# B-head meta-token scores computed from a zero-padded two-component key tile built on GpSimd, using one PSUM bank

A Trainium2 kernel in raw Bass, reviewed for correctness before it was run.

## The reference

~~~python
import math
import jax, jax.numpy as jnp
from jax import lax
import numpy as np
D_MODEL = 1024
BATCH = 1
SEQ = 1024
DEPTH = 2
N_META = 16
BLOCK = 128
PAD = BLOCK - N_META
WINDOW = 128
ROPE_THETA = 10000.0
HEAD_DIM = 64
A_HEADS = 4
A_KV_HEADS = 2
A_WIDTH = A_HEADS * HEAD_DIM
B_HEADS = 4
B_QK_DIM = HEAD_DIM
B_V_DIM = 2 * HEAD_DIM
B_WIDTH = B_HEADS * B_V_DIM
C_HEADS = 4
C_DK = HEAD_DIM
C_DV = HEAD_DIM
C_WIDTH = C_HEADS * C_DV
C_CHUNK = 16
D_MIX = A_WIDTH + B_WIDTH + C_WIDTH
IN_SPLITS = (A_WIDTH, A_KV_HEADS * HEAD_DIM, A_KV_HEADS * HEAD_DIM, A_WIDTH,
             2 * B_HEADS * B_QK_DIM, 2 * B_HEADS * B_QK_DIM, B_WIDTH, B_WIDTH,
             C_HEADS * C_DK, C_WIDTH, C_HEADS * C_DK, C_HEADS * C_DK, C_WIDTH)
N_IN = sum(IN_SPLITS)
ALPHA = (2 * DEPTH) ** 0.25
BETA = (8 * DEPTH) ** -0.25
LN_EPS = 1e-5
RMS_EPS = 1e-6
NEG = -1e30
F_MIN = 1e-30
kernel_name = "hymba_style_bidir_hybrid_block"
def layer_norm(x, g, b):
    xf = x.astype(jnp.float32)
    mu = jnp.mean(xf, axis=-1, keepdims=True)
    var = jnp.mean(jnp.square(xf - mu), axis=-1, keepdims=True)
    y = (xf - mu) * lax.rsqrt(var + LN_EPS) * g.astype(jnp.float32) + b.astype(jnp.float32)
    return y.astype(x.dtype)
def rms_norm(x, w):
    xf = x.astype(jnp.float32)
    return xf * lax.rsqrt(jnp.mean(jnp.square(xf), axis=-1, keepdims=True) + RMS_EPS) * w.astype(jnp.float32)
def rope_tables(lp):
    pos = (jnp.arange(lp) - PAD).astype(jnp.float32)
    inv = ROPE_THETA ** (-jnp.arange(0, HEAD_DIM, 2, dtype=jnp.float32) / HEAD_DIM)
    ang = pos[:, None] * inv[None, :]
    return jnp.cos(ang)[:, None, :], jnp.sin(ang)[:, None, :]
def rotary(x, cos, sin):
    xf = x.astype(jnp.float32)
    x1, x2 = jnp.split(xf, 2, axis=-1)
    return jnp.concatenate([x1 * cos - x2 * sin, x2 * cos + x1 * sin], axis=-1).astype(x.dtype)
def window_gqa(q, k, v, sink):
    bsz, lp = q.shape[:2]
    nb = lp // BLOCK
    grp = A_HEADS // A_KV_HEADS
    qb = q.reshape(bsz, nb, BLOCK, A_KV_HEADS, grp, HEAD_DIM)
    def band(t):
        tb = t.reshape(bsz, nb, BLOCK, A_KV_HEADS, HEAD_DIM)
        tp = jnp.pad(tb, ((0, 0), (1, 1), (0, 0), (0, 0), (0, 0)))
        return jnp.concatenate([tp[:, :-2], tp[:, 1:-1], tp[:, 2:]], axis=2)
    k_band, v_band = band(k), band(v)
    k_meta, v_meta = k[:, PAD:PAD + N_META], v[:, PAD:PAD + N_META]
    scale = HEAD_DIM ** -0.5
    s_band = jnp.einsum('bnqhgd,bnkhd->bnhgqk', qb, k_band).astype(jnp.float32) * scale
    s_meta = jnp.einsum('bnqhgd,bmhd->bnhgqm', qb, k_meta).astype(jnp.float32) * scale
    blk = jnp.arange(nb)[:, None]
    q_pos = blk * BLOCK + jnp.arange(BLOCK)[None, :]
    k_pos = (blk - 1) * BLOCK + jnp.arange(3 * BLOCK)[None, :]
    kp = k_pos[:, None, :]
    ok = (jnp.abs(q_pos[:, :, None] - kp) <= WINDOW) & (kp >= PAD + N_META) & (kp < lp)
    s_band = jnp.where(ok[None, :, None, None], s_band, NEG)
    sink_logit = jnp.broadcast_to(sink.astype(jnp.float32).reshape(1, 1, A_KV_HEADS, grp, 1, 1),
                                  s_meta.shape[:-1] + (1,))
    p = jax.nn.softmax(jnp.concatenate([sink_logit, s_meta, s_band], axis=-1), axis=-1).astype(v.dtype)
    out = (jnp.einsum('bnhgqm,bmhd->bnqhgd', p[..., 1:1 + N_META], v_meta)
           + jnp.einsum('bnhgqk,bnkhd->bnqhgd', p[..., 1 + N_META:], v_band))
    return out.reshape(bsz, lp, A_HEADS, HEAD_DIM)
def diff_attention(q, k, v, lam, key_ok):
    bsz, lp = q.shape[:2]
    nb = lp // BLOCK
    qb = q.reshape(bsz, nb, BLOCK, B_HEADS, 2, B_QK_DIM).swapaxes(0, 1)
    scale = B_QK_DIM ** -0.5
    def attend(q_blk):
        s = jnp.einsum('bqhcd,bkhcd->bhcqk', q_blk, k).astype(jnp.float32) * scale
        s = jnp.where(key_ok, s, NEG)
        p = jax.nn.softmax(s, axis=-1)
        a = p[:, :, 0] - lam * p[:, :, 1]
        return jnp.einsum('bhqk,bkhv->bqhv', a.astype(v.dtype), v)
    out = lax.map(attend, qb)
    return out.swapaxes(0, 1).reshape(bsz, lp, B_HEADS, B_V_DIM)
def hgrn2_chunked(q, k, v, logf):
    bsz, lp, nh, dk = q.shape
    dv = v.shape[-1]
    n = lp // C_CHUNK
    q, k, v, logf = (t.reshape(bsz, n, C_CHUNK, nh, t.shape[-1]) for t in (q, k, v, logf))
    b = jnp.cumsum(logf, axis=2)
    incl = jnp.tril(jnp.ones((C_CHUNK, C_CHUNK), dtype=bool))
    diff = b[:, :, :, None] - b[:, :, None, :]
    decay = jnp.exp(jnp.where(incl[None, None, :, :, None, None], diff, NEG))
    scores = jnp.einsum('bnthk,bnshk,bntshk->bnhts', q, k, decay)
    intra = jnp.einsum('bnhts,bnshv->bnthv', scores, v)
    b_last = b[:, :, -1]
    u = jnp.einsum('bnshk,bnshv->bnhkv', k * jnp.exp(b_last[:, :, None] - b), v)
    d_chunk = jnp.exp(b_last)
    def step(s, inp):
        dc, uc = inp
        return dc[..., None] * s + uc, s
    s0 = jnp.zeros((bsz, nh, dk, dv), jnp.float32)
    _, s_prev = lax.scan(step, s0, (d_chunk.swapaxes(0, 1), u.swapaxes(0, 1)))
    s_prev = s_prev.swapaxes(0, 1)
    inter = jnp.einsum('bnthk,bnhkv->bnthv', q * jnp.exp(b), s_prev)
    return (intra + inter).reshape(bsz, lp, nh, dv)
def mixer_layer(x, w_in, w_out, sink, lam_params, subln_w, lb, c_norm_w, lam_init, cos, sin, valid):
    bsz, seq_len, _ = x.shape
    lp = seq_len + PAD
    dt = x.dtype
    h = jnp.pad(x @ w_in, ((0, 0), (PAD, 0), (0, 0)))
    idx = [int(i) for i in np.cumsum(IN_SPLITS)[:-1]]
    (qa, ka, va, ga, qb, kb, vb, gb, qc, ic, zf, zb, gc) = jnp.split(h, idx, axis=-1)
    qa = rotary(qa.reshape(bsz, lp, A_HEADS, HEAD_DIM), cos, sin)
    ka = rotary(ka.reshape(bsz, lp, A_KV_HEADS, HEAD_DIM), cos, sin)
    va = va.reshape(bsz, lp, A_KV_HEADS, HEAD_DIM)
    ya = window_gqa(qa, ka, va, sink).reshape(bsz, lp, A_WIDTH) * jax.nn.silu(ga)
    qb = rotary(qb.reshape(bsz, lp, 2 * B_HEADS, B_QK_DIM), cos, sin).reshape(bsz, lp, B_HEADS, 2, B_QK_DIM)
    kb = rotary(kb.reshape(bsz, lp, 2 * B_HEADS, B_QK_DIM), cos, sin).reshape(bsz, lp, B_HEADS, 2, B_QK_DIM)
    vb = vb.reshape(bsz, lp, B_HEADS, B_V_DIM)
    lp32 = lam_params.astype(jnp.float32)
    lam = jnp.exp(jnp.sum(lp32[0] * lp32[1])) - jnp.exp(jnp.sum(lp32[2] * lp32[3])) + lam_init
    ob = diff_attention(qb, kb, vb, lam, valid)
    ob = rms_norm(ob, subln_w.reshape(B_HEADS, B_V_DIM)) * (1.0 - lam_init)
    yb = ob.reshape(bsz, lp, B_WIDTH).astype(dt) * jax.nn.silu(gb)
    qc = jax.nn.silu(qc).reshape(bsz, lp, C_HEADS, C_DK).astype(jnp.float32)
    ic = ic.reshape(bsz, lp, C_HEADS, C_DV).astype(jnp.float32)
    lb_h = lb.reshape(C_HEADS, C_DK)
    vmask = valid[None, :, None, None]
    def gates(z):
        z = z.reshape(bsz, lp, C_HEADS, C_DK).astype(jnp.float32)
        f = lb_h + (1.0 - lb_h) * jax.nn.sigmoid(z)
        logf = jnp.log(jnp.maximum(f, F_MIN))
        kk = (1.0 - lb_h) * jax.nn.sigmoid(-z)
        return jnp.where(vmask, kk, 0.0), jnp.where(vmask, logf, 0.0)
    k_f, logf_f = gates(zf)
    k_b, logf_b = gates(zb)
    y_f = hgrn2_chunked(qc, k_f, ic, logf_f)
    flip = lambda t: jnp.flip(t, axis=1)
    y_b = flip(hgrn2_chunked(flip(qc), flip(k_b), flip(ic), flip(logf_b)))
    oc = rms_norm(y_f + y_b, c_norm_w.reshape(C_HEADS, C_DV))
    yc = oc.reshape(bsz, lp, C_WIDTH).astype(dt) * jax.nn.silu(gc)
    y = jnp.concatenate([ya, yb, yc], axis=-1)[:, PAD:]
    return y @ w_out
def setup_inputs(seed: int = 0) -> dict:
    key = jax.random.key(seed)
    ks = jax.random.split(key, 14)
    nrm = jax.random.normal
    return {
        "x": nrm(ks[0], (BATCH, SEQ, D_MODEL), jnp.float32),
        "meta": nrm(ks[1], (N_META, D_MODEL), jnp.float32),
        "emb_ln_g": 1.0 + 0.02 * nrm(ks[2], (D_MODEL,), jnp.float32),
        "emb_ln_b": 0.02 * nrm(ks[3], (D_MODEL,), jnp.float32),
        "w_in": nrm(ks[4], (DEPTH, D_MODEL, N_IN), jnp.float32) * D_MODEL ** -0.5,
        "w_out": nrm(ks[5], (DEPTH, D_MIX, D_MODEL), jnp.float32) * (D_MIX ** -0.5) * BETA,
        "a_sink": 0.5 * nrm(ks[6], (DEPTH, A_HEADS), jnp.float32),
        "b_lam": 0.1 * nrm(ks[7], (DEPTH, 4, B_QK_DIM), jnp.float32),
        "b_subln_w": 1.0 + 0.02 * nrm(ks[8], (DEPTH, B_WIDTH), jnp.float32),
        "c_lb_logits": 0.5 * nrm(ks[9], (DEPTH, C_HEADS * C_DK), jnp.float32),
        "c_norm_w": 1.0 + 0.02 * nrm(ks[10], (DEPTH, C_WIDTH), jnp.float32),
        "ln_g": 1.0 + 0.02 * nrm(ks[11], (DEPTH, D_MODEL), jnp.float32),
        "ln_b": 0.02 * nrm(ks[12], (DEPTH, D_MODEL), jnp.float32),
    }
def reference(x, meta, emb_ln_g, emb_ln_b, w_in, w_out, a_sink, b_lam, b_subln_w, c_lb_logits, c_norm_w, ln_g, ln_b):
    bsz = x.shape[0]
    h = jnp.concatenate([jnp.broadcast_to(meta[None].astype(x.dtype), (bsz, N_META, D_MODEL)), x], axis=1)
    h = layer_norm(h, emb_ln_g, emb_ln_b)
    lp = h.shape[1] + PAD
    cos, sin = rope_tables(lp)
    valid = jnp.arange(lp) >= PAD
    p_lb = jax.nn.softmax(c_lb_logits.astype(jnp.float32), axis=0)
    lb_all = jnp.cumsum(p_lb, axis=0) - p_lb[0:1]
    for l in range(DEPTH):
        lam_init = 0.8 - 0.6 * math.exp(-0.3 * l)
        y = mixer_layer(h, w_in[l], w_out[l], a_sink[l], b_lam[l], b_subln_w[l], lb_all[l], c_norm_w[l],
                        lam_init, cos, sin, valid)
        h = layer_norm(ALPHA * h + y, ln_g[l], ln_b[l])
    return h[:, N_META:]
_drawn_inputs = setup_inputs
def setup_inputs(seed=0):
    import zlib
    import numpy as np
    out = dict(_drawn_inputs(seed))
    spreads = {}
    factors = {'meta': 3.306,
     'a_sink': 64.0,
     'b_subln_w': 23.769,
     'c_lb_logits': 6.551,
     'c_norm_w': 25.026}
    for name, (base, spread) in spreads.items():
        noise = np.random.default_rng([zlib.crc32(name.encode()), seed]).standard_normal(out[name].shape)
        drawn = base * np.exp(spread * noise) if base else spread * noise
        out[name] = __import__('jax').numpy.asarray(drawn.astype(out[name].dtype))
    for name, factor in factors.items():
        out[name] = (out[name] * factor).astype(out[name].dtype)
    return out
~~~

## The kernel before

This version passed the check below.

Parts that the change does not touch are left out, as marked.

~~~python
from contextlib import ExitStack
import numpy as np
import concourse.bass as bass
from concourse import mybir
ALU = mybir.AluOpType
ACT = mybir.ActivationFunctionType
F32 = mybir.dt.float32
F32R = mybir.dt.float32r
I32 = mybir.dt.int32
AX = mybir.AxisListType
P = 128
DM = 1024
DEPTH = 2
META = 16
HD = 64
REAL = 8
TILES = REAL + 1
MT = REAL
TOK = REAL * P + META
KT = DM // P
CW = 256
W_LOADS = 2
W_PIECES = 4
PIECE = KT // W_PIECES
SCALE = HD ** -0.5
ALPHA = (2 * DEPTH) ** 0.25
LN_EPS, RMS_EPS, NEG = 1e-5, 1e-6, -1e30
G_MAX = 1e19
LAM_INIT = [0.8 - 0.6 * float(np.exp(-0.3 * l)) for l in range(DEPTH)]
QA, KA, VA, GA, QB, KB, VB, GB, QC, IC, ZF, ZB, GC = (
    0, 256, 384, 512, 768, 1280, 1792, 2304, 2816, 3072, 3328, 3584, 3840)
LEVELS = 8
HALF = [0] + [2 ** (i - 1) for i in range(1, LEVELS)]
SPAN = [(0, 4 * P), (4 * P, TOK)]
# ... lines 35 to 37 left out
SEG_N = [TOK if h <= META else REAL * P for h in (1, 2, 4, 8, 16, 32, 64, 128)]
SEG_LEN = [n // h for n, h in zip(SEG_N, (1, 2, 4, 8, 16, 32, 64, 128))]
SEG_AT = [sum(SEG_LEN[:i]) for i in range(8)]
SEG_ALL = sum(SEG_LEN)
GROUPS = ["C0", "C1", "A", "B0", "B1", "B2", "B3"]
B_HEADS = ["B0", "B1", "B2", "B3"]
Y_COL = {"A": 0, "B0": 256, "B1": 384, "B2": 512, "B3": 640, "C0": 768, "C1": 896}
Y_WIDTH = {g: 256 if g == "A" else 128 for g in GROUPS}
Y_SLOTS = 4
Y_LAG = 3
H_LAG = 4
GE_SLOTS = 3
def rows(t):
    return META if t == MT else P
def q_tiles(l):
    return TILES if l < DEPTH - 1 else REAL
def cols(t):
    return slice(t * P, t * P + rows(t))
def numbered(keys):
    return {k: i + 1 for i, k in enumerate(keys)}
def chunk_list():
# ... lines 59 to 76 left out
CHUNKS = [(l, *c) for l in range(DEPTH) for c in chunk_list()]
CHUNK = {(l, g, name): i for i, (l, g, name, _) in enumerate(CHUNKS)}
T_PIECES = [(0, 348), (348, 346), (694, 346)]
T_TILES = [2, 5, 8]
BESIDE = {("B2", "qk"): "B0", ("B3", "qk"): "B1", ("O", 0): "B2", ("O", 1): "B3"}
# ... lines 82 to 108 left out
FILL = {g: fills(g) for g in ("C0", "C1")}
PLACES = ["pre"] + [("lev", i) for i in range(2 * LEVELS)] + [("u", i) for i in range(TILES)] + ["st"] \
# ... lines 111 to 120 left out
START_AFTER = [[] for _ in range(TILES + 1)]
# ... lines 122 to 137 left out
LEVEL_STEPS = [(lev, half) for lev in range(LEVELS) for half in range(2)]
# ... lines 139 to 155 left out
def bank_plan():
# ... lines 157 to 165 left out
    for l in range(DEPTH):
# ... lines 167 to 198 left out
        n = q_tiles(l)
        for t in range(n):
            if t + 1 < n:
                add(("qT", l, "A", t + 1), 7)
            for h in range(4):
                add(("pT", l, "A", t, h), 6 + h % 2)
                if t + 1 < n:
                    add(("s", l, "A", t + 1, h), 2 + h)
            if t + 2 < n:
                add(("unit", l, "A", "q", t + 2), 1)
            add(("unit", l, "A", "g", t), 1)
            add(("o", l, "A", t), 0)
        for x in range(TILES):
            add(("unit", l, "B0", "qk", x), x % 2)
            add(("qkT", l, "B0", x), 6)
        for c in range(2):
            add(("meta", l, "B0", c), 6 + c)
            add(("s", l, "B0", 0, c), 2 + 2 * c)
        for g, nx in b_passes(l):
            for t, made, before in b_steps(l, nx):
                if b_step(l, g, t, 1):
                    for c in range(2):
                        add(("s", l, *b_step(l, g, t, 1), c), 2 + 2 * c)
                add(("aT", l, g, t, 0), 0)
                add(("aT", l, g, t, 1), 1)
                for x in before:
                    add(("qkT", l, nx, x), 6)
                for x in made:
                    add(("unit", l, nx, "qk", x), 7)
                add(("aT", l, g, t, 2), 6)
                add(("o", l, g, t), 0)
                if nx and t == n - 2:
                    for c in range(2):
                        add(("meta", l, nx, c), 6 + c)
                if not nx and t >= Y_LAG:
                    transposed("y", l, t - Y_LAG, (7, 6))
        for t in range(n - Y_LAG, n):
            transposed("y", l, t, (7, 6))
        for c in range(DM // CW):
            for t in units(l, "O", c):
                add(("unit", l, "O", c, t), t % 2)
        if l < DEPTH - 1:
            for t in range(TILES - H_LAG + 1):
                transposed("h", l + 1, t, h_banks(t))
    return plan
BANK = bank_plan()
HT = [("h", 0, TILES)] + [x for l in range(DEPTH) for x in
                          [("y", l, q_tiles(l))] + ([("h", l + 1, TILES)] if l < DEPTH - 1 else [])]
T_SPLIT = numbered([(w, l, t, j) for w, l, n in HT for t in range(n) for j in range(2)])
NORM = numbered([("I", t) for t in range(TILES)] + [(l, t) for l in range(DEPTH) for t in range(q_tiles(l))])
HEADS_IN = [(l, g, x, t) for l in range(DEPTH) for g, x in [("A", "kv"), ("A", "q")] + [(h, "qk") for h in B_HEADS]
            for t in units(l, g, x)]
ROPE = numbered(HEADS_IN)
QK_HI = numbered(HEADS_IN)
Y_OUT = numbered([(l, g, t) for l in range(DEPTH) for g in GROUPS for t in range(q_tiles(l))])
LEVEL = numbered([(l, g, lev, half) for l in range(DEPTH) for g in ("C0", "C1")
                  for lev in range(1, LEVELS) for half in range(2)])
SEG = numbered([(l, g, lev, half) for l in range(DEPTH) for g in ("C0", "C1")
                for lev in range(LEVELS + 1) for half in range(2)])
C_PAIR = numbered([(l, g) for l in range(DEPTH) for g in ("C0", "C1")])
RSTD = numbered([("I", t) for t in range(TILES)] + [x for l in range(DEPTH) for x in
                [(l, g, t) for g in GROUPS if g != "A" for t in range(q_tiles(l))]
                + [(l, t) for t in range(q_tiles(l))]])
A_HEAD = numbered([(l, t, h) for l in range(DEPTH) for t in range(q_tiles(l)) for h in range(4)])
A_PV = numbered([(l, t, h) for l in range(DEPTH) for t in range(q_tiles(l)) for h in range(3)])
A_KV = numbered([(l, t) for l in range(DEPTH) for t in range(TILES)])
B_COMP = numbered([(l, g, t, c) for l in range(DEPTH) for g in B_HEADS for t in range(q_tiles(l)) for c in range(2)])
B_STEP = numbered([(l, g, t) for l in range(DEPTH) for g in B_HEADS for t in range(q_tiles(l))])
B_HEAD = numbered([(l, g) for l in range(DEPTH) for g in B_HEADS])
# ... lines 268 to 272 left out
GATE = numbered([(l, *x) for l in range(DEPTH) for x in gate_units(l)])
VG = numbered([k for k in GATE if k[2] == "vg"])
VG_AT = {n: k for k, n in VG.items()}
# ... lines 276 to 298 left out
BAND_W = 512 + 384 + 256
CONSTS = shape_constants()
# ... lines 301 to 306 left out
def build(nc, x, meta, emb_ln_g, emb_ln_b, w_in, w_out, a_sink, b_lam, c_lb_logits, norm_cols,
          ln_g, ln_b, eye, rope_cos, rope_sin, pair_mask, band_mask, out):
    top = ExitStack()
    def sb(stack, name, shape, dt=F32):
        return stack.enter_context(nc.sbuf_tensor(name, shape, dt))
    def sem(name):
        return top.enter_context(nc.semaphore(name))
    h_dram = nc.dram_tensor("h_dram", (TILES, P, DM), F32, kind="Internal").ap()
    y_dram = nc.dram_tensor("y_dram", (TILES, P, DM), F32, kind="Internal").ap()
# ... lines 316 to 364 left out
    KF_, QB_, QF_, KB_ = range(4)
# ... lines 366 to 370 left out
    vg_c = sb(sc, "vg_c", [P, TILES, 2 * P])
    qk = sb(sc, "qk", [P, 4, TOK])
    q_c = sb(sc, "q_c", [P, TOK])
    k_sel = sb(sc, "k_sel", [P, TOK])
# ... lines 375 to 382 left out
    ge_a = sb(sa, "ge_a", [P, 2, 256])
    q_a = sb(sa, "q_a", [P, 2, 4, P], F32R)
    k_a = sb(sa, "k_a", [P, 4, TOK], F32R)
    s_a = sb(sa, "s_a", [P, 2, 4, 512])
    pT_a = sb(sa, "pT_a", [P, 2, 4, P])
    sa.close()
    sB = ExitStack()
    nat_b = sb(sB, "nat_b", [P, 2, 256])
    rb = sb(sB, "rb", [P, 2, 256])
    p0_b = sb(sB, "p0_b", [P, 2, TILES * P])
    p1_b = sb(sB, "p1_b", [P, TOK])
    aT_b = sb(sB, "aT_b", [P, TILES, P])
    o_b = sb(sB, "o_b", [P, 2, P])
    b_junk = sb(sB, "b_junk", [P, P])
    meta_s = sb(sB, "meta_s", [P, 2, 2, TILES, META])
    qk_b = sb(sB, "qk_b", [P, 2, 4, TOK], F32R)
    sB.close()
    y_load = qk_b[:, 1].bitcast(F32).rearrange("p s t -> p (s t)")[:, 0:2 * DM].rearrange("p (s c) -> p s c", s=2)
    psum = top.enter_context(nc.psum_tensor("psum", [P, 8, 512], F32))
    filled = [sem(f"bank{b}_filled") for b in range(8)]
    released = [sem(f"bank{b}_released") for b in range(8)]
    consts_in = sem("consts_in")
    setup_in = sem("setup_in")
    norm_w_in = sem("norm_w_in")
    w_loaded = [[sem(f"w_loaded{i}_{j}") for j in range(W_LOADS)] for i in range(2)]
    w_hi_done = sem("w_hi_done")
    w_split = sem("w_split")
    ident_in = sem("ident_in")
    rows_in = [sem(f"rows_in{t}") for t in range(TILES)]
    ln_in = sem("ln_in")
    y_in = [sem(f"y_in{i}") for i in range(2)]
# ... lines 414 to 421 left out
    w_scaled = sem("w_scaled")
    gate_den = sem("gate_den")
    gate_sig = sem("gate_sig")
    gate_ready = sem("gate_ready")
    seg_ready = sem("seg_ready")
    level_selected = sem("level_selected")
    scores_c_ready = sem("scores_c_ready")
    state_ready = sem("state_ready")
    roped = sem("roped")
    qk_hi = sem("qk_hi")
    a_kv_out = sem("a_kv_out")
    a_masked = sem("a_masked")
    a_exp = sem("a_exp")
    a_sinks = sem("a_sinks")
    a_pv = sem("a_pv")
    b_meta = sem("b_meta")
    b_max = sem("b_max")
    b_comb = sem("b_comb")
    b_pad = sem("b_pad")
    b_y = sem("b_y")
    setup_v = sem("setup_v")
    setup_s = sem("setup_s")
    vec = sem("vec")
    sca = sem("sca")
    block = top.enter_context(nc.Block())
    def view(t, p0, np_, off, dims):
        full = t[:]
        width = full.ap[0][0]
        return bass.AP(tensor=full.tensor, offset=p0 * width + off, ap=[[width, np_], *dims])
    def h_rows(h, j, t):
        return h[:, 0:KT * TOK].rearrange("p (k c) -> p k c", k=KT)[:, 4 * j:4 * j + 4, cols(t)]
    def head_no(g):
        return int(g[1])
    def slot_of(g):
        return (head_no(g) + 1) % 2
    def bank(key):
        return BANK[key][0]
    def wait_free(eng, key):
        b, n = BANK[key]
        if n:
            eng.wait_ge(released[b], n)
    def wait_filled(eng, key):
        b, n = BANK[key]
        eng.wait_ge(filled[b], n + 1)
    def wait_read(eng, key):
        b, n = BANK[key]
        eng.wait_ge(released[b], n + 1)
    def wait_y(eng, l, g, t):
        if g[0] == "B":
            eng.wait_ge(b_y, B_STEP[l, g, t])
        else:
            wait_read(eng, ("o", l, g, t))
    def group_end(eng, l, g):
        wait_y(eng, l, g, q_tiles(l) - 1)
    def level_ap(lev, side, p0, np_, a, n):
# ... lines 477 to 493 left out
    def _(sp):
# ... lines 495 to 537 left out
        for t in range(REAL):
# ... lines 539 to 542 left out
            if t == 3:
                load_chunk(0, "C0", "qf")
        sp.dma_start(hbuf[0:META, MT], meta).then_inc(rows_in[MT], 16)
        load_chunk(0, "C0", "b")
        for dst, src in ((pair_sb[:], pair_mask), (cos_sb[:], rope_cos), (sin_sb[:], rope_sin),
                         (band_sb[:], band_mask)):
            sp.dma_start(dst, src).then_inc(consts_in, 16)
        sp.dma_start(sink_sb[:], a_sink.partition_broadcast(P)).then_inc(consts_in, 16)
        sp.dma_start(norm_w[:], norm_cols).then_inc(norm_w_in, 16)
        save_h(-1, range(TILES))
        for l in range(DEPTH):
# ... lines 554 to 596 left out
            else:
                save_h(l, range(n))
        sp.wait_ge(out_saved, 16 * REAL)
    @block.gpsimd
    def _(pool):
        def beside_maximum(l, head, n, c):
            step = b_step(l, head, n, 1)
            if c == 0:
                wait_filled(pool, ("s", l, *step, 1))
            else:
                pool.wait_ge(b_max, B_COMP[l, *step, 0])
        def split_chunk(l, g, name, head=None):
            i = CHUNK[l, g, name]
            n = sum(p[1] for p in CHUNKS[i][3])
            for j in range(W_PIECES):
                ks = slice(j * PIECE, (j + 1) * PIECE)
                raw, hi, lo = (w[:, i % 2, ks, 0:n] for w in (w_raw, w_hi, w_lo))
                pool.wait_ge(w_loaded[i % 2][j * W_LOADS // W_PIECES], 16 * loads_before(i))
                if head:
                    beside_maximum(l, head, j, 0)
                if g == "O" and j:
                    pool.wait_ge(norm_w_in, 16)
                    pool.tensor_tensor(raw, raw, view(norm_w, 0, P, l * 6 + (j - 1) * PIECE, [[1, PIECE], [0, n]]),
                                       ALU.mult).then_inc(w_scaled, 1)
                    pool.wait_ge(w_scaled, (W_PIECES - 1) * (l * (DM // CW) + name) + j)
                pool.tensor_copy(hi, raw).then_inc(w_hi_done, 1)
                pool.wait_ge(w_hi_done, W_PIECES * i + j + 1)
                if head:
                    beside_maximum(l, head, j, 1)
                pool.tensor_tensor(lo, raw, hi.bitcast(F32), ALU.subtract).then_inc(w_split, 1)
        def add_ln_bias(l, tiles):
            for t in tiles:
                pool.wait_ge(scaled, NORM[l, t])
                row = hbuf[0:rows(t), t, :]
                pool.tensor_tensor(row, row, ln_w[0:rows(t), 1, :], ALU.add).then_inc(h_ready, 1)
        add_ln_bias("I", range(2))
        split_chunk(0, "C0", "qf")
        add_ln_bias("I", range(2, 7))
        split_chunk(0, "C0", "b")
        add_ln_bias("I", range(7, TILES))
        for l in range(DEPTH):
            for g, name in [(g, name) for g, name, _ in chunk_list()][2:]:
                if name == "vg" and g in ("B0", "B1"):
                    pool.wait_ge(seg_ready, SEG[l, "C" + g[1], 1, 1])
                split_chunk(l, g, name, BESIDE.get((g, name)))
            if l < DEPTH - 1:
                split_chunk(l + 1, "C0", "qf")
                add_ln_bias(l, range(7))
                split_chunk(l + 1, "C0", "b")
                add_ln_bias(l, range(7, TILES))
            else:
                add_ln_bias(l, range(q_tiles(l)))
    @block.tensor
    def _(pe):
        def split_product(out_ap, lhs, rhs, ks, i):
            for k in ks:
                if k % PIECE == 0:
                    pe.wait_ge(w_split, W_PIECES * i + k // PIECE + 1)
                for a, b in ((0, 0), (1, 0), (0, 1)):
                    last = nc.tensor.matmul(out_ap, lhs[a](k), rhs[b](k), start=k == 0 and a + b == 0,
                                            stop=k == KT - 1 and b == 1)
            return last
        def project(l, g, name, x, half=None):
            key = ("unit", l, g, name, x)
            i, b = CHUNK[l, g, name], bank(key)
            if half != 1:
                if g[0] == "C" and name != "vg":
# ... lines 664 to 682 left out
            if half != 0:
                last.then_inc(filled[b], 1)
        def transpose_h(l, t):
            pe.wait_ge(h_ready, NORM["I" if l == 0 else l - 1, t])
            transpose_rows("h", l, t, hbuf[:, t])
        def transpose_y(l, t):
            pe.wait_ge(y_in[t % 2], 16 * (sum((q_tiles(m) + 1 - t % 2) // 2 for m in range(l)) + t // 2 + 1))
            transpose_rows("y", l, t, y_load[:, t % 2])
        def transpose_rows(what, l, t, src):
            for j in range(2):
                key = (what, l, t, j)
                b = bank(key)
                wait_free(pe, key)
                for k in range(4):
                    c = (4 * j + k) * P
                    last = nc.tensor.transpose(psum[:, b, k * P:k * P + rows(t)], src[0:rows(t), c:c + P],
                                               ident[0:rows(t), 0:rows(t)])
                last.then_inc(filled[b], 1)
        def mix_c(l, g):
            def fill(place):
# ... lines 703 to 705 left out
            for i, (lev, half) in enumerate(LEVEL_STEPS):
# ... lines 707 to 710 left out
                for first, n in level_fills(half, lev):
# ... lines 712 to 715 left out
                    for j in range(n):
                        a = (first + j) * P
                        for hh in range(2):
# ... lines 719 to 723 left out
                            last = nc.tensor.matmul(o_ap, k_sel[p0:p0 + HD, a:a + m], q_ap, start=True, stop=True)
                    last.then_inc(filled[b], 1)
                fill(("lev", i))
            for half in range(2):
                pe.wait_ge(seg_ready, SEG[l, g, LEVELS, half])
                wait_read(pe, ("level", l, g, LEVELS - 1, 4 * half))
            def k_transposes(t):
                key = ("knat", l, g, t)
                wait_free(pe, key)
                for d in range(2):
                    last = nc.tensor.transpose(psum[0:rows(t), bank(key), d * P:(d + 1) * P],
                                               qk[:, k_slot(d), cols(t)], ident[:])
                last.then_inc(filled[bank(key)], 1)
            order = [MT, *range(REAL)]
            k_transposes(order[0])
            for i, t in enumerate(order):
# ... lines 740 to 746 left out
                for d in range(2):
                    last = nc.tensor.matmul(psum[:, bank(key), d * P:(d + 1) * P], k_nat[0:rows(t), i % 2, d, :],
                                            vg_c[0:rows(t), t, 0:P], start=True, stop=True)
                last.then_inc(filled[bank(key)], 1)
            fill("st")
            pe.wait_ge(state_ready, C_PAIR[l, g])
            pe.wait_ge(scores_c_ready, C_PAIR[l, g])
            for t in range(q_tiles(l)):
# ... lines 755 to 766 left out
                for hh in range(2):
                    s_ap = pc_meta[:, hh, :] if t == MT else pc[:, t, hh, :]
                    last = nc.tensor.matmul(psum[0:m, b + hh, 0:HD], s_ap, vg_c[0:m, t, hh * HD:(hh + 1) * HD],
                                            start=False, stop=True)
                last.then_inc(filled[b], 1)
                fill(("o", t))
        def transposes_of(key, x, src):
            l, g, t = key[1:]
            b = bank(key)
            pe.wait_ge(roped, ROPE[l, g, x, t])
            wait_free(pe, key)
            for j in range(2):
                last = nc.tensor.transpose(psum[:, b, j * P:(j + 1) * P], src(j), ident[:])
            last.then_inc(filled[b], 1)
        def row_product(out_of, q_of, k_of):
            for i, (a, b) in enumerate(((0, 0), (1, 0), (0, 1))):
                last = [nc.tensor.matmul(out_of(r), q_of(a, r), k_of(b, r), start=i == 0, stop=i == 2)
                        for r in range(2)]
            return last
        def mix_a(l):
# ... lines 787 to 792 left out
            def scores(t, p):
# ... lines 794 to 807 left out
                for key, ins in zip(keys, last):
                    ins.then_inc(filled[bank(key)], 1)
            def p_transposes(t, h):
                n, m = window(t)[1], rows(t)
# ... lines 812 to 815 left out
                for j in range(n + 1):
                    last = nc.tensor.transpose(psum[:, b, j * P:j * P + m], s_a[0:m, t % 2, h, j * P:(j + 1) * P],
                                               ident[0:m, 0:m])
                last.then_inc(filled[b], 1)
            def values(t, h):
                f, n = window(t)
# ... lines 822 to 827 left out
                for j in range(n + 1):
                    last = nc.tensor.matmul(psum[0:m, bank(o_key), h * HD:(h + 1) * HD], pT_a[:, h % 2, j, 0:m],
                                            v_a[:, f + j - 1 if j else MT, v0:v0 + HD], start=j == 0, stop=j == n)
                last.then_inc(a_pv if h < 3 else filled[bank(o_key)], 1)
            for t in [*range(TILES), None]:
                if t is not None:
# ... lines 834 to 850 left out
                    project(l, g, "q", t + 2)
                p_transposes(t, 1)
                scores(t + 1, 0)
                values(t, 0)
                p_transposes(t, 2)
                values(t, 1)
                project(l, g, "g", t)
                p_transposes(t, 3)
                scores(t + 1, 1)
                values(t, 2)
                values(t, 3)
        def qk_transposes(l, g, t):
            transposes_of(("qkT", l, g, t), "qk", lambda j: nat_b[:, t % 2, j * P:(j + 1) * P])
        def meta_scores(l, g):
            sl = slot_of(g)
            wait_read(pe, ("qkT", l, g, TILES - 1))
            keys = [("meta", l, g, c) for c in range(2)]
            for key in keys:
                wait_free(pe, key)
            for t in range(q_tiles(l)):
                last = row_product(
                    lambda c: psum[0:rows(t), bank(keys[c]), t * META:(t + 1) * META],
                    lambda i, c: qk_b[c * HD:(c + 1) * HD, sl, 2 * i, cols(t)],
                    lambda i, c: qk_b[c * HD:(c + 1) * HD, sl, 2 * i + 1, cols(MT)])
            for key, ins in zip(keys, last):
                ins.then_inc(filled[bank(key)], 1)
        def pass_b(l, g, nx):
            def scores(step):
                if step is None:
                    return
                g, t = step
                sl = slot_of(g)
                if t == 0:
                    wait_read(pe, ("qkT", l, g, TILES - 1))
                m = rows(t)
                keys = [("s", l, g, t, c) for c in range(2)]
                for key in keys:
                    wait_free(pe, key)
                for i in range(2):
                    last = row_product(
                        lambda c: psum[0:m, bank(keys[c]) + i, :],
                        lambda a, c: qk_b[c * HD:(c + 1) * HD, sl, 2 * a, cols(t)],
                        lambda b, c: qk_b[c * HD:(c + 1) * HD, sl, 2 * b + 1, i * 512:(i + 1) * 512])
                for key, ins in zip(keys, last):
                    ins.then_inc(filled[bank(key)], 1)
            def transposes(t, j):
                m = rows(t)
# ... lines 898 to 900 left out
                for i in range(3):
                    k = 3 * j + i
                    last = nc.tensor.transpose(psum[:, b, i * P:i * P + m],
                                               p0_b[0:m, B_STEP[l, g, t] % 2, k * P:(k + 1) * P], ident[0:m, 0:m])
                last.then_inc(filled[b], 1)
            def values(t):
                m = rows(t)
# ... lines 908 to 912 left out
                for k in range(TILES):
                    if k % 3 == 0:
                        wait_read(pe, ("aT", l, g, t, k // 3))
                    last = nc.tensor.matmul(psum[0:m, b, 0:P], aT_b[:, k, 0:m], vg_b[:, head_no(g), k, 0:P],
                                            start=k == 0, stop=k == TILES - 1)
                last.then_inc(filled[b], 1)
            if g == "B0":
                pe.wait_ge(b_pad, l + 1)
# ... lines 921 to 972 left out
    def _(act):
        n_sca = [0]
        def then(ins):
            n_sca[0] += 1
            ins.then_inc(sca, 1)
            act.wait_ge(sca, n_sca[0])
        def hi_of_rows(what, l, t):
# ... lines 980 to 993 left out
        def gate_in(u):
# ... lines 995 to 997 left out
            if name == "vg":
# ... lines 999 to 1001 left out
                nc.scalar.copy(vg_of(u), psum[:, b, 0:2 * P])
                nc.scalar.activation(ge_of(u), psum[:, b, P:2 * P], ACT.Exp, scale=-1.0).then_inc(released[b], 1)
            elif g == "A":
                if x >= 2:
# ... lines 1006 to 1008 left out
                nc.scalar.activation(ge_a[:, x % 2, :], psum[:, b, 0:256], ACT.Exp, scale=-1.0)\
                    .then_inc(released[b], 1)
            else:
                d, s = piece_of(u)
# ... lines 1013 to 1017 left out
                else:
                    dst = qk[:, k_slot(d), s]
                nc.scalar.activation(dst, src, ACT.Exp, scale=-1.0).then_inc(released[b], 1)
        def sigmoid(u):
            act.wait_ge(gate_den, GATE[u])
# ... lines 1023 to 1042 left out
        def mix_c(l, g):
# ... lines 1044 to 1059 left out
            def k_rows(i, t):
                key = ("knat", l, g, t)
                wait_filled(act, key)
                if i >= 2:
                    wait_filled(act, ("u", l, g, [MT, *range(REAL)][i - 2]))
                m = rows(t)
                nc.scalar.copy(k_nat[0:m, i % 2], psum[0:m, bank(key), 0:2 * P].rearrange("p (d c) -> p d c", d=2))\
                    .then_inc(released[bank(key)], 1)
            order = [MT, *range(REAL)]
            k_rows(0, order[0])
            for i, t in enumerate(order):
# ... lines 1071 to 1076 left out
                for p0 in (0, HD):
                    ins = nc.scalar.copy(uu[p0:p0 + HD, t], src[p0:p0 + HD, :, p0:p0 + HD])
                ins.then_inc(released[bank(key)], 1)
            fill("st")
            for t in range(q_tiles(l)):
# ... lines 1082 to 1096 left out
        def group_a(l):
# ... lines 1098 to 1114 left out
            def evac_probs(t, h):
# ... lines 1116 to 1124 left out
                src = psum[:, bank(key), :].rearrange("p (k c) -> p k c", k=4)
                nc.scalar.copy(pT_a[:, h % 2, 0:n + 1, 0:m], src[:, 0:n + 1, 0:m]).then_inc(released[bank(key)], 1)
            for t in [*range(TILES), None]:
                if t is not None:
                    key = ("unit", l, g, "kv", t)
                    wait_filled(act, key)
                    nc.scalar.copy(v_a[:, t, :], psum[:, bank(key), P:2 * P]).then_inc(a_kv_out, 1)
                if t != 0:
                    kv_hi(TILES - 1 if t is None else t - 1)
# ... lines 1134 to 1142 left out
                if t + 1 < n_q:
                    q_hi(t + 1)
                evac_probs(t, 0)
                evac_probs(t, 1)
                exps(t + 1, 0)
                evac_probs(t, 2)
                exps(t + 1, 1)
                gate_in((l, g, "g", t))
                evac_probs(t, 3)
                sigmoid((l, g, "g", t))
                exps(t + 1, 2)
                exps(t + 1, 3)
        def qk_hi_of(l, g, t):
            head_hi(("qkT", l, g, t), l, g, "qk", qk_b[:, slot_of(g), 0:2, cols(t)])
        def meta_out(l, g):
            for c in range(2):
                key = ("meta", l, g, c)
                n = q_tiles(l)
                wait_filled(act, key)
                if n == TILES:
                    nc.scalar.copy(meta_s[0:META, slot_of(g), c, MT, :], psum[0:META, bank(key), MT * META:TILES * META])
                nc.scalar.copy(meta_s[:, slot_of(g), c, 0:REAL, :].rearrange("p t m -> p (t m)"),
                               psum[:, bank(key), 0:REAL * META]).then_inc(released[bank(key)], 1)
        def pass_b(l, g, nx):
            def exps(step, c):
                g, t = step
                n = B_STEP[l, g, t]
                m, i = rows(t), n % 2
                act.wait_ge(b_max, B_COMP[l, g, t, c])
                b = bank(("s", l, g, t, c))
                probs = p0_b[0:m, i] if c == 0 else p1_b[0:m]
                nc.scalar.activation(probs[:, REAL * P:TOK], meta_s[0:m, slot_of(g), c, t, :], ACT.Exp, scale=SCALE,
                                     bias=neg_max[0:m, i, c:c + 1], accum_out=row_sum[0:m, i, 2 * c + 1:2 * c + 2])
                nc.scalar.activation(probs[:, 0:REAL * P].rearrange("p (i n) -> p i n", i=2), psum[0:m, b:b + 2, :],
                                     ACT.Exp, scale=SCALE, bias=neg_max[0:m, i, c:c + 1],
                                     accum_out=row_sum[0:m, i, 2 * c:2 * c + 1]).then_inc(released[b], 1)
            def evac_probs(t, j):
                key = ("aT", l, g, t, j)
                b, m = bank(key), rows(t)
                wait_filled(act, key)
                if b_step(l, g, t, -1) and j == 0:
                    wait_filled(act, ("o", l, *b_step(l, g, t, -1)))
                nc.scalar.copy(aT_b[:, 3 * j:3 * j + 3, 0:m],
                               psum[:, b, 0:3 * P].rearrange("p (k c) -> p k c", k=3)[:, :, 0:m])\
                    .then_inc(released[b], 1)
            def values_out(t):
                key = ("o", l, g, t)
                n, b = B_STEP[l, g, t], bank(key)
                wait_filled(act, key)
                if n > 2:
                    act.wait_ge(b_y, n - 2)
                nc.scalar.copy(o_b[0:rows(t), n % 2, :], psum[0:rows(t), b, 0:P]).then_inc(released[b], 1)
            def norm(step):
                if step is None:
# ... lines 1197 to 1277 left out
    def _(dve):
        n_vec = [0]
        def then(ins):
            n_vec[0] += 1
            ins.then_inc(vec, 1)
            dve.wait_ge(vec, n_vec[0])
        tt, ts, stt = nc.vector.tensor_tensor, nc.vector.tensor_scalar, nc.vector.scalar_tensor_tensor
        def release(key):
            dve.sem_inc(released[bank(key)], 1)
        def lo_of_rows(what, l, t):
            for j in range(2):
                key = (what, l, t, j)
                dve.wait_ge(hi_split, T_SPLIT[key])
                tt(h_rows(hT_lo, j, t),
                   psum[:, bank(key), :].rearrange("p (k c) -> p k c", k=4)[:, :, 0:rows(t)],
                   h_rows(hT_hi, j, t).bitcast(F32), ALU.subtract).then_inc(released[bank(key)], 1)
        def ln_stats(l, t):
            m = rows(t)
# ... lines 1296 to 1311 left out
        def gate_out(u):
# ... lines 1313 to 1320 left out
            else:
# ... lines 1322 to 1325 left out
                else:
                    k, f = qk[:, k_slot(d), s], seg[:, d, s]
                    then(stt(k, k, one_lb[:, l, p:p + 1], f, ALU.mult, ALU.mult))
                    ins = ts(f, f, one_lb[:, l, p:p + 1], lb[:, l, p:p + 1], ALU.mult, ALU.add)
            ins.then_inc(gate_ready, 1)
        pending = []
        def gate_step(u):
# ... lines 1333 to 1371 left out
        def group_c(l, g):
# ... lines 1373 to 1405 left out
            for i in range(TILES):
                fill(("u", i))
            wait_read(dve, ("u", l, g, REAL - 1))
            fwd = [MT, *range(REAL)]
            bwd = [*range(REAL - 1, -1, -1), MT]
# ... lines 1411 to 1422 left out
            for t in range(q_tiles(l)):
# ... lines 1424 to 1427 left out
                for hh in range(2):
                    hs = slice(hh * HD, (hh + 1) * HD)
                    ins = stt(y_stage[0:m, s, hs], psum[0:m, bank(key) + hh, 0:HD], rstd[0:m, t, hh:hh + 1],
                              vg_c[0:m, t, P + hh * HD:P + (hh + 1) * HD], ALU.mult, ALU.mult)
                ins.then_inc(released[bank(key)], 1)
                fill(("o", t))
        def extend_segments(lev, half):
# ... lines 1435 to 1446 left out
        def rope(key, dst, n, tmp):
# ... lines 1448 to 1457 left out
            for to, frm in ((0, HD // 2), (HD // 2, 0)):
                ins = tt(view(tmp, 0, P, 256 + to, [[HD, n], [1, HD // 2]]),
                         view(psum, 0, P, base + frm, [[HD, n], [1, HD // 2]]),
                         view(sin_sb, 0, P, t * HD + to, [[0, n], [1, HD // 2]]), ALU.mult)
            ins.then_inc(released[bank(key)], 1)
            wait_read(dve, key)
            return lambda: tt(dst, tmp_half(tmp, 0, n, dst), tmp_half(tmp, 256, n, dst), ALU.add).then_inc(roped, 1)
        def tmp_half(tmp, off, n, dst):
            if len(dst.shape) == 4:
                return view(tmp, 0, P, off, [[HD, n], [0, 2], [1, HD]])
            return view(tmp, 0, P, off, [[1, n * HD]])
        def head_lo(key, l, g, x, hi, lo):
# ... lines 1470 to 1472 left out
            tt(lo, psum[:, b, 0:2 * P].rearrange("p (s c) -> p s c", s=2)[:, :, 0:rows(t)], hi.bitcast(F32),
               ALU.subtract).then_inc(released[b], 1)
        def group_a(l):
            g = "A"
# ... lines 1477 to 1528 left out
            for t in range(n_q):
# ... lines 1530 to 1547 left out
                for h in range(4):
                    hs = slice(h * HD, (h + 1) * HD)
                    ins = stt(y_stage[0:m, s, hs], psum[0:m, bank(key), hs], inv_sum[0:m, i, h:h + 1], g_a[0:m, i, hs],
                              ALU.mult, ALU.mult)
                ins.then_inc(released[bank(key)], 1)
        def qk_rope(l, g, t):
            add = rope(("unit", l, g, "qk", t), nat_b[:, t % 2, :], 4, rb)
            if t >= 2:
                wait_filled(dve, ("qkT", l, g, t - 2))
            elif g != "B0":
                wait_filled(dve, ("qkT", l, B_HEADS[head_no(g) - 1], TILES - 1))
            add()
        def qk_lo(l, g, t):
            sl = slot_of(g)
            head_lo(("qkT", l, g, t), l, g, "qk", qk_b[:, sl, 0:2, cols(t)], qk_b[:, sl, 2:4, cols(t)])
        def meta_bound(l, g):
            n = q_tiles(l)
            sl = slot_of(g)
            for c in range(2):
                wait_read(dve, ("meta", l, g, c))
                if n == TILES:
                    then(nc.vector.tensor_reduce(meta_max[0:META, sl, c, MT:TILES], meta_s[0:META, sl, c, MT:TILES, :],
                                                 AX.X, ALU.max))
                then(nc.vector.tensor_reduce(meta_max[:, sl, c, 0:REAL], meta_s[:, sl, c, 0:REAL, :], AX.X, ALU.max))
                if n == TILES:
                    ts(meta_max[0:META, sl, c, MT:TILES], meta_max[0:META, sl, c, MT:TILES], -SCALE, None, ALU.mult)
                then(ts(meta_max[:, sl, c, 0:REAL], meta_max[:, sl, c, 0:REAL], -SCALE, None, ALU.mult))
        def pass_b(l, g, nx):
            def maximum(step, c):
                g, t = step
                n = B_STEP[l, g, t]
                m, i = rows(t), n % 2
                key = ("s", l, g, t, c)
                b = bank(key)
                wait_filled(dve, key)
                then(nc.vector.tensor_reduce(row_max[0:m, i, c:c + 1], psum[0:m, b:b + 2, :], AX.XY, ALU.max))
                stt(neg_max[0:m, i, c:c + 1], row_max[0:m, i, c:c + 1], -SCALE, meta_max[0:m, slot_of(g), c, t:t + 1],
                    ALU.mult, ALU.min).then_inc(b_max, 1)
            def combine(step):
# ... lines 1587 to 1706 left out
N_CONSTS = 5
_INS = ["x", "meta", "emb_ln_g", "emb_ln_b", "w_in", "w_out", "a_sink", "b_lam", "c_lb_logits", "norm_cols",
        "ln_g", "ln_b"]
def kernel(**inputs):
# ... lines 1711 to 1716 left out
    for name, a in [(n, inputs[n]) for n in _INS] + list(CONSTS.items()):
        a = np.ascontiguousarray(a)
        arrays[f"in_{name}"] = a
        args.append(nc.dram_tensor(f"in_{name}", a.shape, mybir.dt.from_np(a.dtype), kind="ExternalInput").ap())
    args.append(nc.dram_tensor("out", (1, REAL * P, DM), F32, kind="ExternalOutput").ap())
# ... lines 1722 to 1725 left out
~~~

## The change

The scores of a B head's queries against the 16 meta keys were two K=64 products per query tile, one per component, in banks 6 and 7. The change has GpSimd build a block-diagonal tile `meta_k`, with component 0 on partitions 0–63 and columns 0–15, and component 1 on partitions 64–127 and columns 16–31. One K=128 product per term then gives both components side by side in bank 7. This halves the small matmuls, frees bank 6 at that point, and lets the Scalar engine evacuate both components together.

~~~diff
--- before.py
+++ after.py
@@ -210,10 +210,10 @@
             add(("o", l, "A", t), 0)
         for x in range(TILES):
             add(("unit", l, "B0", "qk", x), x % 2)
             add(("qkT", l, "B0", x), 6)
+        add(("meta", l, "B0"), 7)
         for c in range(2):
-            add(("meta", l, "B0", c), 6 + c)
             add(("s", l, "B0", 0, c), 2 + 2 * c)
         for g, nx in b_passes(l):
             for t, made, before in b_steps(l, nx):
                 if b_step(l, g, t, 1):
@@ -227,10 +227,9 @@
                     add(("unit", l, nx, "qk", x), 7)
                 add(("aT", l, g, t, 2), 6)
                 add(("o", l, g, t), 0)
                 if nx and t == n - 2:
-                    for c in range(2):
-                        add(("meta", l, nx, c), 6 + c)
+                    add(("meta", l, nx), 7)
                 if not nx and t >= Y_LAG:
                     transposed("y", l, t - Y_LAG, (7, 6))
         for t in range(n - Y_LAG, n):
             transposed("y", l, t, (7, 6))
@@ -394,8 +393,9 @@
     aT_b = sb(sB, "aT_b", [P, TILES, P])
     o_b = sb(sB, "o_b", [P, 2, P])
     b_junk = sb(sB, "b_junk", [P, P])
     meta_s = sb(sB, "meta_s", [P, 2, 2, TILES, META])
+    meta_k = sb(sB, "meta_k", [P, 2, 2 * META], F32R)
     qk_b = sb(sB, "qk_b", [P, 2, 4, TOK], F32R)
     sB.close()
     y_load = qk_b[:, 1].bitcast(F32).rearrange("p s t -> p (s t)")[:, 0:2 * DM].rearrange("p (s c) -> p s c", s=2)
     psum = top.enter_context(nc.psum_tensor("psum", [P, 8, 512], F32))
@@ -433,9 +433,10 @@
     a_masked = sem("a_masked")
     a_exp = sem("a_exp")
     a_sinks = sem("a_sinks")
     a_pv = sem("a_pv")
-    b_meta = sem("b_meta")
+    b_zero = sem("b_zero")
+    b_keys = sem("b_keys")
     b_max = sem("b_max")
     b_comb = sem("b_comb")
     b_pad = sem("b_pad")
     b_y = sem("b_y")
@@ -623,8 +624,25 @@
                 pool.wait_ge(w_hi_done, W_PIECES * i + j + 1)
                 if head:
                     beside_maximum(l, head, j, 1)
                 pool.tensor_tensor(lo, raw, hi.bitcast(F32), ALU.subtract).then_inc(w_split, 1)
+        def zero_meta_keys(l):
+            group_end(pool, l, "A")
+            pool.memset(meta_k[:].bitcast(F32), 0.0).then_inc(b_zero, 1)
+            pool.wait_ge(b_zero, l + 1)
+        def meta_keys(l, g, split_last):
+            pool.wait_ge(w_split, W_PIECES * (CHUNK[l, *split_last] + 1))
+            if g != "B0":
+                wait_filled(pool, ("meta", l, B_HEADS[head_no(g) - 1]))
+            wait_read(pool, ("qkT", l, g, MT))
+            n = 4 * (B_HEAD[l, g] - 1)
+            for part in range(2):
+                for c in range(2):
+                    rs = slice(c * HD, (c + 1) * HD)
+                    pool.tensor_copy(meta_k[rs, part, c * META:(c + 1) * META],
+                                     qk_b[rs, slot_of(g), 2 * part + 1, cols(MT)]).then_inc(b_keys, 1)
+                    n += 1
+                    pool.wait_ge(b_keys, n)
         def add_ln_bias(l, tiles):
             for t in tiles:
                 pool.wait_ge(scaled, NORM[l, t])
                 row = hbuf[0:rows(t), t, :]
@@ -638,8 +656,13 @@
             for g, name in [(g, name) for g, name, _ in chunk_list()][2:]:
                 if name == "vg" and g in ("B0", "B1"):
                     pool.wait_ge(seg_ready, SEG[l, "C" + g[1], 1, 1])
                 split_chunk(l, g, name, BESIDE.get((g, name)))
+                if (g, name) == ("B1", "qk"):
+                    zero_meta_keys(l)
+                    meta_keys(l, "B0", (g, name))
+                if BESIDE.get((g, name)) in B_HEADS[:-1]:
+                    meta_keys(l, B_HEADS[head_no(BESIDE[g, name]) + 1], (g, name))
             if l < DEPTH - 1:
                 split_chunk(l + 1, "C0", "qf")
                 add_ln_bias(l, range(7))
                 split_chunk(l + 1, "C0", "b")
@@ -862,19 +885,17 @@
         def qk_transposes(l, g, t):
             transposes_of(("qkT", l, g, t), "qk", lambda j: nat_b[:, t % 2, j * P:(j + 1) * P])
         def meta_scores(l, g):
             sl = slot_of(g)
+            key = ("meta", l, g)
             wait_read(pe, ("qkT", l, g, TILES - 1))
-            keys = [("meta", l, g, c) for c in range(2)]
-            for key in keys:
-                wait_free(pe, key)
+            pe.wait_ge(b_keys, 4 * B_HEAD[l, g])
+            wait_free(pe, key)
             for t in range(q_tiles(l)):
-                last = row_product(
-                    lambda c: psum[0:rows(t), bank(keys[c]), t * META:(t + 1) * META],
-                    lambda i, c: qk_b[c * HD:(c + 1) * HD, sl, 2 * i, cols(t)],
-                    lambda i, c: qk_b[c * HD:(c + 1) * HD, sl, 2 * i + 1, cols(MT)])
-            for key, ins in zip(keys, last):
-                ins.then_inc(filled[bank(key)], 1)
+                for i, (a, b) in enumerate(((0, 0), (1, 0), (0, 1))):
+                    last = nc.tensor.matmul(psum[0:rows(t), bank(key), t * 2 * META:(t + 1) * 2 * META],
+                                            qk_b[:, sl, 2 * a, cols(t)], meta_k[:, b, :], start=i == 0, stop=i == 2)
+            last.then_inc(filled[bank(key)], 1)
         def pass_b(l, g, nx):
             def scores(step):
                 if step is None:
                     return
@@ -1154,16 +1175,14 @@
                 exps(t + 1, 3)
         def qk_hi_of(l, g, t):
             head_hi(("qkT", l, g, t), l, g, "qk", qk_b[:, slot_of(g), 0:2, cols(t)])
         def meta_out(l, g):
-            for c in range(2):
-                key = ("meta", l, g, c)
-                n = q_tiles(l)
-                wait_filled(act, key)
-                if n == TILES:
-                    nc.scalar.copy(meta_s[0:META, slot_of(g), c, MT, :], psum[0:META, bank(key), MT * META:TILES * META])
-                nc.scalar.copy(meta_s[:, slot_of(g), c, 0:REAL, :].rearrange("p t m -> p (t m)"),
-                               psum[:, bank(key), 0:REAL * META]).then_inc(released[bank(key)], 1)
+            key = ("meta", l, g)
+            wait_filled(act, key)
+            src = psum[:, bank(key), 0:TILES * 2 * META].rearrange("p (t c m) -> p c t m", c=2, m=META)
+            if q_tiles(l) == TILES:
+                nc.scalar.copy(meta_s[0:META, slot_of(g), :, MT, :], src[0:META, :, MT, :])
+            nc.scalar.copy(meta_s[:, slot_of(g), :, 0:REAL, :], src[:, :, 0:REAL, :]).then_inc(released[bank(key)], 1)
         def pass_b(l, g, nx):
             def exps(step, c):
                 g, t = step
                 n = B_STEP[l, g, t]
@@ -1562,10 +1581,10 @@
             head_lo(("qkT", l, g, t), l, g, "qk", qk_b[:, sl, 0:2, cols(t)], qk_b[:, sl, 2:4, cols(t)])
         def meta_bound(l, g):
             n = q_tiles(l)
             sl = slot_of(g)
+            wait_read(dve, ("meta", l, g))
             for c in range(2):
-                wait_read(dve, ("meta", l, g, c))
                 if n == TILES:
                     then(nc.vector.tensor_reduce(meta_max[0:META, sl, c, MT:TILES], meta_s[0:META, sl, c, MT:TILES, :],
                                                  AX.X, ALU.max))
                 then(nc.vector.tensor_reduce(meta_max[:, sl, c, 0:REAL], meta_s[:, sl, c, 0:REAL, :], AX.X, ALU.max))
~~~

## The check

The check is the build for the chip, then a run in the instruction-level simulator with its race detector on. The run must end, and the outputs must be finite and agree with the reference within bounds. The ways it can end:

A. it passes
B. a data race: two accesses to the same memory (SBUF, PSUM or DRAM) that nothing orders, a PSUM bank conflict among them
C. a semaphore race: a wait that different increments can meet, or an increment or clear that is not ordered with a wait and can change what the wait sees
D. deadlock or hang: instructions wait on each other for ever, whether the build finds the cycle, the simulator stops, or the run times out
E. NaN or inf turns up in an output or on the way
F. wrong values: finite, but they differ from the reference by more than the check allows
G. a read of memory that was never written or still holds another tile's data, or an access out of bounds
H. the build refuses the kernel: no space, an operand or instruction that the hardware rules do not allow, or a check of the builder such as low-precision accumulation
I. the chip stops the program with an error

## The review, before the run

**Block-diagonal product.** `qk_b` slots 0 and 1 hold q and k hi, and slots 2 and 3 hold q and k lo. `meta_k[:, part]` comes from slot `2 * part + 1`, and the stationary operand is slot `2 * a`. The three terms (0,0), (1,0), (0,1) match the old `row_product`. The off-diagonal quarters are exact zeros, so the sums are unchanged.

**PSUM layout.** Tile t writes columns 32t to 32t+31, so nine tiles need 288 of 512. Each three-matmul group stops before the next `start`, so clearing the bank's written-bits harms nothing (the skill's PSUM page). `src` as "p c t m" has steps 16, 32, 1. Both copies have equal shapes: [16,2,16] and [128,2,8,16]. Only 16 rows are read for MT, and layer 1 skips that tile.

**Bank counts.** The plan has one bank-7 use per head, with one `filled` on the last matmul and one `released` on the last Act copy. The MT copy precedes that copy on the same in-order engine. The plan position relative to the bank-7 units is unchanged. DVE now waits once, for both components.

**`meta_k` RAW.** The memset is followed by `pool.wait_ge(b_zero, l + 1)`. Four copies each increment `b_keys`, and PE waits `4 * B_HEAD[l, g]`: 4 to 16 in layer 0, 20 to 32 in layer 1. Pool's own count starts at `4 * (B_HEAD - 1)`, which agrees.

**`meta_k` WAR.** For B1 to B3, Pool waits until the previous head's meta matmuls are filled. For B0, the memset follows `group_end(pool, l, "A")`. That wait also covers the overlaid C and A tensors and, in layer 1, the dirtied zeros. Next-layer C writes follow all of B and O.

**Source keys.** `wait_read(pool, ("qkT", l, g, MT))` is the DVE lo release, which itself follows the Act hi write. MT is tile 8, the last transpose. Slot reuse two heads later is ordered through `b_keys`, PE, `filled` and Act's `meta_out`. The `y_load` DMA comes later still.

**Deadlock.** B0 keys come after the B1 qk split. Its weight buffer comes from a chunk used before B0's meta product, so nothing cycles. B1 keys follow the B2 qk split, whose last wait is `b_max` of step 4 in B0's pass. PE needs the keys at t = n−2, which is 7 or 6. B2 and B3 keys follow the B3 qk and O 0 splits in the same pattern. `("O", 1)` maps to B3, which `B_HEADS[:-1]` excludes. The `w_split` wait equals what Pool has already issued.

PE progress in a pass now depends on the next chunk's load. The SP stream is hidden, so a load placed after that pass's last store would hang. `BESIDE` already schedules those splits within the pass, which argues against that placement.

**Same-engine hazards.** Act's later read of `meta_s` is ordered through `released[7]`, DVE's bound and `b_max`. Pool copies read only `qk_b`, which Act and DVE wrote, so the skill's GPSIMD warning about cross-core staleness does not apply.

**Space.** `meta_k` adds 256 bytes per partition to sB, about 59 KB. The C overlay already has 8544 visible floats plus hidden tensors and may be larger. A refusal needs a margin under 256 bytes.

**Dtypes.** The memset writes float32 zeros through `.bitcast(F32)` into an F32R tile, and zeros need no rounding. The baseline already writes F32 into `qk_b`, another F32R matmul tensor, through `y_load`. A whole-tensor producer check that also counts such a DMA write would already have refused that.

**Names.** `b_meta` is removed. No visible use remains, and the old `meta_out` and `meta_bound` did not use it. The key `("meta", l, g)` is consistent in the plan, PE, Act, DVE and Pool.

**Least trusted place:** Pool's new position on PE's critical path in `meta_keys`, because it relies on SP load order that cannot be read here. The bitcast memset feeding an F32R matmul comes next.

Chances: A 79%, B 4%, C 1%, D 6%, E 1%, F 2%, G 1%, H 5%, I 1%.

Forecast: A

## The result

The version passed the check. It also gave the right result on a Trainium2 chip.

## Which parts matter

Each of these was run through the same check:

- the change without its part at lines 627 to 642 (from `def add_ln_bias(l, tiles):`) of the kernel before: deadlocked ("DeadlockException: Deadlock detected! / simulate(): machine quiescent with 27 timeline(s) still parked — deadlock: /   core 0 I-19121: parked on SemWait { wait: SyncWait { sync_type: semaphore, id: 107, ant_name: Some("bank7_filled"), wait_mode: sem_ge_imm, wait_value: Some(27), wait_reg: None }, receive_overhead_ns: 8 }")

## Why

The version passed, and these orderings and counts carry it.

**Keys before the product.** In `meta_scores`, PE runs `pe.wait_ge(b_keys, 4 * B_HEAD[l, g])` before any matmul reads `meta_k`. Pool makes four copies per head, each with `.then_inc(b_keys, 1)`, and starts its own count at `4 * (B_HEAD[l, g] - 1)`. Heads B0 to B3 reach 4, 8, 12, 16 in layer 0 and 20, 24, 28, 32 in layer 1.

The run without the Pool part deadlocked. In code order, PE waits on `b_keys`, then issues the matmuls, and the last of them increments bank 7's `filled`. In `meta_out`, Act waits with `wait_filled(act, key)` for that increment. With the Pool part gone, nothing raises `b_keys`, so PE holds back the increment that Act waits for.

The message shows `bank7_filled` at 27. The visible plan for layer 0 has 26 earlier bank-7 uses: 18 `pT` entries (two heads over nine tiles) and 8 `qT` entries. If the hidden plan lines add none, 27 is the first meta key. The message does not name the engine.

**Source keys.** `wait_read(pool, ("qkT", l, g, MT))` waits for DVE's lo subtraction, which releases the bank and itself reads the hi part. MT is tile 8, whose columns are the ones copied. Waiting on the roped rows or on the filled bank instead would have left the copies unordered with the writes to `qk_b` (not run).

**Reuse of `meta_k`.** For B1 to B3, Pool waits with `wait_filled(pool, ("meta", l, B_HEADS[head_no(g) - 1]))`, which is raised by the last of the previous head's meta matmuls. The `b_max` waits in the split just before it are on that same previous head, whose maxima use `meta_max`, which DVE computes after that product is read out, so this wait may be redundant (not run).

**Zeros.** K=128 sums both components, so the off-diagonal quarters must be zero. The copies never touch them, so one memset serves all four heads of a layer. It is repeated per layer after `group_end(pool, l, "A")`, because the B tensors are allocated from a stack that is closed and may share space with the C and A tensors. A single memset for both layers could leave other data in those quarters (not run).

**No cycle with the passes.** B1's keys follow the split of chunk B2 `qk`, whose last wait is `b_max` at step 4 of B0's pass. PE needs them only at t = n−2, which is 7 in layer 0 and 6 in layer 1. `BESIDE.get((g, name)) in B_HEADS[:-1]` gives B2 and B3 the same shape and leaves out `("O", 1)`. Building a head's keys after the next chunk that `BESIDE` lists would put them behind maxima of a pass that PE cannot start without those keys (not run).

**Layout.** Tile t fills columns 32t to 32t+31, so nine tiles use 288 of 512, and `"p (t c m) -> p c t m"` reads them back by component. Swapping c and t inside the brackets of that pattern would mix components and tiles (not run). Each three-matmul group ends before the next `start`.

The evidence does not settle whether each wait is needed on its own, since only the whole Pool part was removed. It also does not show the margin in SBUF or whether the change is faster.

## On a chip

The version also gave the right result on a Trainium2 chip, so correctness there rests on that run rather than on the simulator alone. In general a simulator pass, or a single chip run, can leave timing-dependent faults open: the GPSIMD skill page says consecutive Pool instructions are no barrier between its cores, and here every copy is followed by a `b_keys` wait. Nothing shown measures speed.

## The review in hindsight

The forecast was right. The deciding step was placing Pool's new waits against PE's need for the keys: "whose last wait is `b_max` of step 4 in B0's pass. PE needs the keys at t = n−2, which is 7 or 6." Together with the `b_keys` counts, that closed the deadlock case as far as the visible code allows. The run with the Pool part removed bears out the dependence the review trusted least: PE cannot go on without `meta_keys`.

The load order on SP was rightly marked as unreadable, and the pass settles it.

The bank-count step was right that the plan position on bank 7 is unchanged. It could also have written down the 26 earlier bank-7 uses that the visible plan shows in layer 0.

## What to carry to other kernels

When an engine is given a new task that another engine waits for, find every wait in front of that task and show that each can be met without the waiter going past its own wait. Here the run without the producer ended in a deadlock. Check the producer's increments per trip against the consumer's wait over all heads and layers. When two products are merged through a zero-padded operand, check who writes the zeros, what may dirty them, and that they are written again after that.
